# A change to a kernel

A Trainium2 kernel in raw Bass. Each change is traced through the code before it is run; then its result is given, and at the end why.

## The inputs

From the reference program:

~~~python
D_MODEL = 1024
BATCH = 1
SEQ = 1024
DEPTH = 2
DEC_BATCH = 8
DEC_SEQ = 4
PAST_LEN = 8192
PAGE_SIZE = 128
MIX_W = D_MODEL
N_MIXERS = 4
BRANCH_W = MIX_W // N_MIXERS
S5_CH = 16
S5_GROUPS = BRANCH_W // S5_CH
S5_STATE = 64
HGRN_HEADS = 4
HGRN_DK = 64
HGRN_DV = BRANCH_W // HGRN_HEADS
MLSTM_HEADS = 4
MLSTM_DH = BRANCH_W // MLSTM_HEADS
RET_HEADS = 4
RET_DK = 32
RET_DV = BRANCH_W // RET_HEADS
ROPE_BASE = 10000.0
CHUNK = 64
EPS = 1e-6
LOGI_PAD = -1e30
PROJ_SIZES = (
    BRANCH_W, BRANCH_W,
    HGRN_HEADS * HGRN_DK, HGRN_HEADS * HGRN_DK, BRANCH_W, BRANCH_W,
    BRANCH_W, BRANCH_W, BRANCH_W, BRANCH_W, MLSTM_HEADS, MLSTM_HEADS, BRANCH_W,
    RET_HEADS * RET_DK, RET_HEADS * RET_DK, BRANCH_W, BRANCH_W,
)
D_IN = sum(PROJ_SIZES)
kernel_name = 'hymba_style_s5_hgrn2_mlstm_retnet_step'
~~~

The reference program's inputs, by name, type and shape:

~~~text
x_prompt: float32 [1, 1024, 1024]
x_sample: float32 [8, 4, 1024]
state_s5_re: float32 [2, 8, 16, 64]
state_s5_im: float32 [2, 8, 16, 64]
state_hgrn: float32 [2, 8, 4, 64, 64]
state_mlstm_C: float32 [2, 8, 4, 64, 64]
state_mlstm_n: float32 [2, 8, 4, 64]
state_mlstm_m: float32 [2, 8, 4]
state_ret: float32 [2, 8, 4, 32, 64]
norm_w: float32 [2, 1024]
w_in: float32 [2, 1024, 3592]
w_out: float32 [2, 1024, 1024]
final_norm_w: float32 [1024]
s5_lambda_re: float32 [2, 16, 64]
s5_lambda_im: float32 [2, 16, 64]
s5_B_re: float32 [2, 16, 64, 16]
s5_B_im: float32 [2, 16, 64, 16]
s5_C_re: float32 [2, 16, 16, 64]
s5_C_im: float32 [2, 16, 16, 64]
s5_D: float32 [2, 256]
s5_log_dt: float32 [2, 16]
s5_w_glu: float32 [2, 256, 256]
hgrn_lb_logits: float32 [2, 256]
mlstm_b_i: float32 [2, 4]
mlstm_b_f: float32 [2, 4]
~~~

## The kernel

This version passes the check below. Parts that the changes do not touch are left out, as marked.

~~~python
from contextlib import ExitStack
import numpy as np
import concourse.bass as bass
from concourse import mybir
F32 = mybir.dt.float32
F32R = mybir.dt.float32r
U8 = mybir.dt.uint8
ALU = mybir.AluOpType
ACT = mybir.ActivationFunctionType
AX = mybir.AxisListType.X
P = 128
D = 1024
KT = D // P
SEQ, DEPTH, NB, DSEQ = 1024, 2, 8, 4
PAST = 8192
HALF = SEQ // 2
TS = NB * DSEQ
W = HALF + TS
WP = HALF + P
CH = 128
NCH = HALF // CH
WC = 264
D_IN = 3592
EPS = 1e-6
BLOCKS = [
# ... lines 26 to 33 left out
BLOCK = {b[0]: b for b in BLOCKS}
# ... lines 35 to 39 left out
    def inc(self, key):
        assert key in self.value and key not in self.fired, (self.name, key)
        self.fired.add(key)
        return self.sem, self.unit
    def at(self, key):
        return self.sem, self.value[key]
# ... lines 46 to 48 left out
    def inc(self):
        self.n += 1
        return self.sem, 1
    def now(self):
        return self.sem, self.n
class Bank:
    def __init__(self, nc, ctx, name, uses, tensor):
        self.t = tensor
        self.full = Signal(nc, ctx, name + "_full", uses)
        self.free = Signal(nc, ctx, name + "_free", uses)
    def claim(self, pe, key):
        i = self.full.keys.index(key)
        if i:
            pe.wait_ge(*self.free.at(self.full.keys[i - 1]))
# ... lines 63 to 75 stand in the diff
        return out
    a, b = groups(a), groups(b)
    out, i, j = [], 0, 0
    while i < len(a) or j < len(b):
        if j >= len(b) or (i < len(a) and i * len(b) <= j * len(a)):
            out += a[i]
            i += 1
# ... lines 83 to 88 stand in the diff
def make_plan(parts):
    passes = range(2 * DEPTH)
    def project(n, br, after=None):
        out, late = [], []
        for b in BLOCKS:
            if b[0][:2] == br and br in parts:
                ks = pieces_of_block(n, b[0])
                for k in ks:
                    out += [(("proj", n, b[0]), ("mm", k))] + late
                    if long_piece(k):
                        out += [(("proj", n, b[0]), ("mm2", k))]
                    late = [(("proj", n, b[0]), ("take", k))]
                late += (after or {}).get(b[0], [])
        return out + late
    def mix(n, br):
        if br not in parts:
            return []
        cs, out = range(NCH + n % 2), []
        if br == "hg":
            out += [((br, n, 0), x) for x in ("A0", "AX", "A1")]
            for c in cs:
                more = c + 1 in cs
                out += [((br, n, c), "B0")]
                out += [((br, n, c + 1), "A0")] * more
                out += [((br, n, c), "P")]
                out += [((br, n, c + 1), "AX")] * more
                out += [((br, n, c), "Q")]
                out += [((br, n, c - 1), "D")] * (c > 0)
                out += [((br, n, c), "I")] * (c == NCH)
                out += [((br, n, c), "C")]
                out += [((br, n, c + 1), "A1")] * more
                out += [((br, n, c), "N")]
                out += [((br, n, c), "S")] * (c == NCH)
            out += [((br, n, cs[-1]), "D")]
            return out
        for c in cs:
            out.append(((br, n, c), "B0"))
            if c:
                out.append(((br, n, c - 1), "D"))
            out += [((br, n, c), "I")] * (c == NCH)
            out += [((br, n, c), "C"), ((br, n, c), "N")]
            out += [((br, n, c), "S")] * (c == NCH)
        return out + [((br, n, cs[-1]), "D")]
    def norm(n):
        return [(("norm", n), t) for t in range(NCH + n % 2)]
# ... lines 134 to 169 stand in the diff
                plan += [(("last",), (1, b, t)) for b in range(4)] + done[NCH + t:NCH + t + 1]
    return plan
# ... lines 172 to 177 left out
CONST = {}
# ... lines 179 to 183 left out
    first = np.ones(W + TS, np.float32)
    first[0:HALF:CH] = 0
    first[HALF::DSEQ] = 0
    parts = {
        "ident": np.eye(P),
        "reset": np.broadcast_to(first, (P, W + TS)),
        "causal": t >= p,
        "cneg": np.where(t >= p, 0.0, -1e30),
        "causal_s": same & tri,
# ... lines 193 to 199 left out
    at, cols = 0, []
    for k, a in parts.items():
        a = np.asarray(a, np.float32)
        full = np.zeros((P, a.shape[1]), np.float32)
# ... lines 204 to 216 left out
    for half in range(2):
# ... lines 218 to 225 left out
def trunk_kernel(nc, inp, out, parts=("hg", "ml", "rt", "s5")):
    plan = make_plan(parts)
    ctx = ExitStack()
    with ctx:
        def sb(name, shape, dt=F32):
            return ctx.enter_context(nc.sbuf_tensor(name, shape, dt))
        def signal(name, keys, unit=1):
            return Signal(nc, ctx, name, keys, unit)
        def tiles_of(n):
            return range(NCH + n % 2)
        def chunk_len(c):
            return CH if c < NCH else TS
# ... lines 238 to 243 left out
        final_tiles = [("final", t) for t in range(2 * NCH + 1)]
# ... lines 245 to 247 left out
        pieces = [part[1] for s, part in plan if s[0] == "proj" and part[0] == "mm"]
        out_pieces = [k for s in steps if s[0] == "out" for k in outs_of(s[1])]
        w_loads, proj_uses = [], []
        for s, part in plan:
# ... lines 252 to 265 left out
        bank_of = {k: i % 3 for i, k in enumerate(proj_uses)}
        wslot = {k: i % 2 for i, k in enumerate(w_loads)}
# ... lines 268 to 281 left out
        for s, part in plan:
# ... lines 283 to 314 left out
        psum = ctx.enter_context(nc.psum_tensor("psum", [P, 8, 512], F32))
        PB = [Bank(nc, ctx, f"proj{i}", [k for k in proj_uses if bank_of[k] == i], psum[:, i, :]) for i in range(3)]
# ... lines 317 to 326 left out
        with nc.sbuf_tensor("tail_x", [P, 2 * D], F32) as tail_x:
# ... lines 328 to 330 left out
        wraw = sb("wraw", [P, 2, KT, WC])
# ... lines 332 to 335 left out
        mixT = sb("mixT", [P, 10, W])
        xo = sb("xo", [P, 3, 256])
        th = sb("th", [P, 2, 512])
# ... lines 339 to 351 left out
        small = sb("small", [P, 64])
# ... lines 353 to 378 left out
        R1.at = 0
        hq, hk, hcum = R1.take(2 * W), R1.take(2 * W), R1.take(2 * W)
        hv, hgate = R1.take(5, 256), R1.take(5, 256)
        at = R1.at
        E = R1.take(10, 2 * CH)
        R1.at = at
        hf, hu = R1.take(2 * W), R1.take(2 * W)
        R1.at = 0
        rq, rk = R1.take(4, W), R1.take(W)
        rv, rgate = R1.take(5, 256), R1.take(5, 256)
        at = R1.at
        rtab, rtmp = R1.take(4, W), R1.take(2, HALF)
        R1.at = at
        xt, normw = R1.take(2, D), R1.take(D)
        mq, mk = R2.take(4, W), R2.take(2, W)
        mvv, mo, mgate = R2.take(5, 4, 65), R2.take(5, 256), R2.take(5, 256)
        ifc = R2.take(5, 8)
        rows = R2.take(5, W, rows=4)
        G_, SP_, M_, WK_, A_ = range(5)
        R2.at = 0
        cB, cBb, cCn, cCT = R2.take(2, 8, 16), R2.take(2, 8, 16), R2.take(2, 2, P), R2.take(2, 8, 16)
        cV, cW = R2.take(2, 8, 9, 16), R2.take(2, 8, 8, 16)
        cE = R2.take(2, 8, 64)
        at = R2.at
        ct = [R2.take(8 * 9 * 16) for _ in range(2)]
        R2.at = at
        cWT = R2.take(8, 2, P)
        cK = cW.rearrange("p r q s c -> p (r q s c)")[0:16, :].rearrange("p (g x) -> p g x", g=16)
        R2.at = 0
        ux, U = R2.take(2, W), R2.take(16, 72)
        sG = R2.take(2, 8, 64)
        at = R2.at
        sX, sE = R2.take(2, 8, 65), R2.take(2, 8, 64)
        R2.at = at
        yT = R2.take(2, W)
        R2.at = at + 8 * 65 * 2 + 1024
        sMx = R2.take(16 * P)
        sWT, sT = sMx.rearrange("p (q r x) -> p q r x", q=8, r=2), sMx.rearrange("p (g x) -> p g x", g=16)
        at = R2.at
        sV = R2.take(2, 8, P)
        R2.at = at
        stmp = [R2.take(8, 64) for _ in range(2)]
        R2.at = at
        yg = R2.take(2, W)
        R2.at = at + 2048
# ... lines 424 to 437 left out
        s5p = sb("s5p", [P, 2, 16, 9])
# ... lines 439 to 445 left out
        gate_of = {"hg": hgate, "rt": rgate, "ml": mgate}
        x1 = nc.dram_tensor("x1", (SEQ + TS, D), F32, kind="Internal").ap()
        x2 = nc.dram_tensor("x2", (SEQ + TS, D), F32, kind="Internal").ap()
        LAST = 2 * DEPTH - 1
        tail_rows = {NCH - 1 + i: tail_x[:, i * D:(i + 1) * D].rearrange("p (a x) -> p a x", a=2) for i in range(2)}
        for i in range(2):
            tail_rows[i] = hq2.rearrange("p a x -> p (a x)")[:, i * D:(i + 1) * D].rearrange("p (a x) -> p a x", a=2)
        tail_rows[2] = mixT[:, 2:4, 0:HALF]
        def tail_block(t, b):
            return tail_rows[t][0:chunk_len(t), b // 2, b % 2 * 256:b % 2 * 256 + 256]
        def tail_weights(b):
            if b < 2:
                return wraw[:, wslot[(LAST, "wo", b)], :, 0:256]
            return tail_w[:, hslot[(LAST, ("s5_x", "s5_g")[b - 2])], :, 0:256]
        def x_rows(x, n, t):
            return x[n % 2 * HALF + t * P:n % 2 * HALF + (t + 1) * P, :] if t < NCH else x[SEQ:SEQ + TS, :]
        def x_src(n, t):
            if n >= 2:
                return x_rows(x1, n, t)
            return x_rows(inp["x_prompt"][0], n, t) if t < NCH else inp["x_sample"].rearrange("b s d -> (b s) d")
# ... lines 466 to 469 left out
        params = signal("params", ["lb", "s5", "D"])
        nw_in = signal("nw_in", [s[1] for s in steps if s[0] == "norm"] + ["final"], 16)
        xt_in = [signal(f"xt_in{s}", [k for k in norm_tiles + final_tiles[:NCH] if tslot[k] == s], 16) for s in range(2)]
# ... lines 473 to 480 stand in the diff
        y_out = [signal(f"y_out{s}", [k for k in final_tiles[:NCH] if tslot[k] == s], 16) for s in range(2)]
        wr_in = [signal(f"wr_in{s}", [k for k in w_loads if wslot[k] == s], 16) for s in range(2)]
        whi_done = signal("whi_done", in_blocks)
        wlo_done = signal("wlo_done", [b + (g,) for b in in_blocks for g in range(4)])
        th_keys = [k for k in pieces if BLOCK[k[1]][4] == "av"]
        th_done = signal("th_done", th_keys)
# ... lines 487 to 489 left out
        rot_done = signal("rot_done", range(2 * DEPTH))
        ml_clear = signal("ml_clear", range(2 * DEPTH))
        tab_in = signal("tab_in", range(2 * DEPTH), 16)
        pool_done = Chain(nc, ctx, "pool_done")
        act_done = Chain(nc, ctx, "act_done")
        dve_done = Chain(nc, ctx, "dve_done")
# ... lines 496 to 533 left out
        set_dve = signal("set_dve", [s + (i,) for s in s5sets for i in ("E", "V", "W")])
# ... lines 535 to 549 left out
        def piece_psum(key):
# ... lines 551 to 558 stand in the diff
        def split_after(s, part):
# ... lines 560 to 573 left out
        def by_chunk(buf, j, at, ln, rows=slice(0, P)):
# ... lines 575 to 589 left out
        def _(sp):
            def load_x(k):
                n, t = k
                if k in final_tiles:
                    src = x_rows(x2, 0, t)
                else:
                    src = x_src(n, t)
                prev = before(all_tiles, k, 2)
                if prev is not None:
                    if prev in final_tiles:
                        sp.wait_ge(*y_out[tslot[prev]].at(prev))
                    else:
                        sp.wait_ge(*PB[bank_of[("norm",) + prev + (1,)]].full.at(("norm",) + prev + (1,)))
                sp.dma_start(xt[0:chunk_len(t), tslot[k], :], src).then_inc(*xt_in[tslot[k]].inc(k))
            def stored(n):
                for s in range(3):
# ... lines 606 to 612 stand in the diff
            sp.dma_start(dt_pairs, inp["s5_log_dt"].rearrange("l (q a) -> (l q) a", a=2)).then_inc(*row_in.inc("dt"))
            sp.dma_start(param_rows[0:16, 0, :], inp["s5_lambda_re"].rearrange("l (q a) p -> (l q) (a p)", a=2)).then_inc(*row_in.inc("re"))
            sp.dma_start(param_rows[0:16, 1, :], inp["s5_lambda_im"].rearrange("l (q a) p -> (l q) (a p)", a=2)).then_inc(*row_in.inc("im"))
# ... lines 616 to 630 left out
            for s, part in plan:
# ... lines 632 to 695 left out
                elif s[0] == "s5" and part == "s":
# ... lines 697 to 703 left out
                    for t in range(nt):
                        src = (Yall[16 * t:16 * t + 16, :].rearrange("p (g b) -> p g b", g=16) if t < 8
# ... lines 706 to 709 left out
                    if odd:
                        sp.wait_ge(*s5_rows.at(s + ("p",)))
                        for ri, nm in enumerate(("re", "im")):
                            sp.dma_start(out["d_s5_" + nm][l].rearrange("b (q a) p -> (b q) (a p)", a=2), state_rows[0:64, 1, ri, :]).then_inc(*s5_out.inc(s + (ri, "d")))
# ... lines 714 to 737 stand in the diff
                        load_x(("final", 0))
                        load_x(("final", 1))
# ... lines 740 to 810 left out
                elif s[0] == "final":
# ... lines 812 to 817 left out
                    for a in range(2) if part >= NCH else ():
                        t = part - NCH
                        dst = out["y_prompt"][0, part * P:(part + 1) * P, :] if t < NCH else out["y_sample"].rearrange("b s d -> (b s) d")
                        sp.wait_ge(*tail_done.at((t, a)))
                        sp.dma_start(dst[:, a * HALF:(a + 1) * HALF], tail_rows[t][0:chunk_len(t), a, :]).then_inc(*tail_out.inc((t, a)))
                elif s[0] == "last" and part == (0,) + LAST_ORDER[0]:
                    k = last_piece[(LAST, "s5_g")]
                    sp.wait_ge(*PB[bank_of[k]].full.at(k))
# ... lines 826 to 832 stand in the diff
        @block.gpsimd
        def _(pool):
            for v, x in ((epow[:, :], -0.5), (ST[:, :, :], 0.0), (STs[:, :, :], 0.0), (ssq[:, :], 0.0), (ssq_rest[:, :], 0.0), (mixT[:, :, :], 0.0), (hq2[:, :, :], 0.0), (D32[:, :, :], 0.0)):
# ... lines 836 to 839 left out
            def split_low():
                b = blocks.pop(0)
                prev = before(in_blocks, b, 2)
# ... lines 843 to 870 left out
                    nc.gpsimd.tensor_scalar(rs[0:T, :], mv[0:T, :, 1], EPS if s[0] == "rt" else 4 * EPS, 4.0,
                                            ALU.add, ALU.mult).then_inc(*pool_done.inc())
# ... lines 873 to 878 left out
        def _(act):
            act.wait_ge(*pool_setup.at("all"))
            blocks = list(in_blocks)
            def split_high():
                b = blocks.pop(0)
                prev = before(in_blocks, b, 2)
# ... lines 885 to 887 left out
                width = BLOCK[b[1]][2]
                nc.scalar.activation(whi[:, hslot[b], :, 0:width], wraw[:, wslot[b], :, 0:width], ACT.Copy).then_inc(*whi_done.inc(b))
            loads = list(w_loads[2:])
            def load_until(i):
                while loads and len(w_loads) - len(loads) <= i:
                    k = loads.pop(0)
                    prev = before(w_loads, k, 2)
                    if prev[1] == "wo":
                        act.wait_ge(*PB[bank_of[(prev[0], prev[2], tiles_of(prev[0])[-1])]].full.at((prev[0], prev[2], tiles_of(prev[0])[-1])))
# ... lines 897 to 902 stand in the diff
                tail = k in final_tiles[NCH:]
                prev = before(all_tiles, k, 2)
                if prev is not None:
# ... lines 906 to 936 left out
            def take_piece(k):
# ... lines 938 to 950 left out
                if kind == "av":
                    i = th_keys.index(k)
                    if i >= 2:
# ... lines 954 to 965 stand in the diff
                if name == "hg_f":
                    dsts = by_chunk(hf, k[2], at, ln)
                    for i, (dst, of) in enumerate(dsts):
                        nc.scalar.activation(dst, of(ps), ACT.Copy).then_inc(*(done if i == len(dsts) - 1 else act_done.inc()))
                elif name == "ml_q":
                    act.wait_ge(*ml_clear.at(n))
                    for par in range(2):
                        r = slice(par * 64, par * 64 + 64)
                        nc.scalar.activation(mq[r, 2 * k[2] + par, at:at + ln], ps[r, :], ACT.Copy).then_inc(
                            *(done if par else act_done.inc()))
# ... lines 976 to 984 stand in the diff
                    for a, e, tau, base in parts_:
                        size = HALF if base == 0 else TS
                        dst = ux[:, k[2], base:base + size].rearrange("p (t b) -> p t b", t=tau)[:, :, (a - base) // tau:(e - base) // tau]
# ... lines 988 to 994 stand in the diff
                    if t == 0:
                        if n:
                            ks = [k for k in th_keys if k[0] < n]
# ... lines 998 to 1195 left out
                elif s in mixes and part == "I":
                    act.wait_ge(*upd.full.at(s + ("inter",)))
                    r = 65 if s[0] == "ml" else 64
                    nc.scalar.activation(oT[0:r, :, :], upd.t[0:r, 0:128].rearrange("p (h t) -> p h t", h=4), ACT.Copy).then_inc(*upd.free.inc(s + ("inter",)))
                elif s in mixes and part == "D":
                    br, n, c = s
# ... lines 1202 to 1212 stand in the diff
        @block.vector
        def _(dve):
            keep_phase = []
            def settle():
                dve.wait_ge(*dve_done.now())
# ... lines 1218 to 1248 left out
            def take_piece(k):
# ... lines 1250 to 1255 left out
                if kind == "av":
                    dve.wait_ge(*th_done.at(k))
                    i = th_keys.index(k) % 2
                    if name == "hg_q":
                        v = th[:, i, 0:ln]
                        dsts = by_chunk(hq, k[2], at, ln)
                        for i, (dst, of) in enumerate(dsts):
                            nc.vector.scalar_tensor_tensor(dst, of(v), 1.0, of(ps), ALU.add, ALU.mult).then_inc(
                                *(bank.free.inc(k) if i == len(dsts) - 1 else dve_done.inc()))
                        return
# ... lines 1266 to 1274 stand in the diff
                dve.wait_ge(*tab_in.at(n))
                q = k[2] == 0
                a, b = rtmp[:, 0, 0:ln], rtmp[:, 1, 0:ln]
# ... lines 1278 to 1294 left out
            for s, part in plan:
                if s[0] == "norm":
# ... lines 1297 to 1302 left out
                    r = chunk_len(t)
                    for g in range(2):
                        u = ("norm", n, t, g)
# ... lines 1306 to 1316 stand in the diff
                            dve.wait_ge(*set_out.at(("s5set", n, 10)))
                        nc.vector.memset(mq, 0.0).then_inc(*dve_done.inc())
                        nc.vector.memset(mvv[:, :, :, 64:65], 1.0).then_inc(*ml_clear.inc(n))
                    if part[1] == (n, "rt_qk", 0, 0):
# ... lines 1321 to 1324 left out
                        nc.vector.memset(rq, 0.0).then_inc(*dve_done.inc())
# ... lines 1326 to 1332 stand in the diff
                    def cmul(o, a, b, t, u, conj=False, neg=False):
                        tt(t, a[0], b[0], ALU.mult)
                        tt(u, a[1], b[1], ALU.mult)
                        settle()
                        tt(o[0], t, u, ALU.subtract)
                        settle()
                        tt(t, a[0], b[1], ALU.mult)
                        tt(u, a[1], b[0], ALU.mult)
                        settle()
                        if neg:
                            nc.vector.scalar_tensor_tensor(o[1], t, -1.0, u, ALU.mult, ALU.subtract).then_inc(*dve_done.inc())
                        else:
                            tt(o[1], t, u, ALU.add)
                        settle()
# ... lines 1347 to 1430 left out
                    if part == "p3":
# ... lines 1432 to 1447 left out
                        keep_phase[:] = [s5_phase, (FR, FI)]
# ... lines 1449 to 1462 stand in the diff
                        settle()
# ... lines 1464 to 1466 left out
                        tt(cE[:, 0], cE[:, 0], t, ALU.mult)
# ... lines 1468 to 1487 stand in the diff
                        dve.wait_ge(*set_out.at(("s5set", 0, 10)))
                        dve.wait_ge(*set_zero.at(set_zero.keys[-1]))
                    k = last_piece[(n, "s5_x")]
# ... lines 1491 to 1495 left out
                elif s[0] == "s5" and part in ("w", "w2", "w3"):
                    n, l = s[1], s[1] // 2
                    odd = n % 2
# ... lines 1499 to 1862 left out
                elif s[0] == "last":
                    h, b, t = part
                    r = chunk_len(t)
                    bank = PB[bank_of[s + part]]
                    dve.wait_ge(*bank.full.at(s + part))
                    if h:
# ... lines 1869 to 1875 stand in the diff
                        nc.vector.tensor_tensor(v, v, bank.t[g * r:g * r + r, 0:w], ALU.add).then_inc(*(bank.free.inc(s + part) if g == 3 or t < NCH else dve_done.inc()))
                elif s[0] == "final":
                    dve.wait_ge(*nw_in.at("final"))
                    scale_rows(("final", part))
        @block.tensor
        def _(pe):
# ... lines 1882 to 1887 left out
            for s, part in plan:
# ... lines 1889 to 1900 left out
                elif s[0] == "proj" and part[0] in ("mm", "mm2"):
# ... lines 1902 to 1904 left out
                    for k in [part[1]]:
                        bank = PB[bank_of[k]]
                        if part[0] == "mm":
                            bank.claim(pe, k)
                        if part[0] == "mm" and k == [q for q in pieces if q[:2] == b][0]:
                            for t in tiles_of(n):
                                for g in range(2):
                                    u = ("norm", n, t, g)
                                    pe.wait_ge(*PB[bank_of[u]].free.at(u))
# ... lines 1914 to 1919 stand in the diff
                                    _, c0, ln = piece_psum(k)
                                    c = slice(c0, c0 + ln)
# ... lines 1922 to 1928 stand in the diff
                            mm.then_inc(*bank.full.inc(k))
                elif s[0] == "s5set" and part == "e":
# ... lines 1931 to 2125 left out
                            mm = nc.tensor.matmul(scores.t[p0:p0 + dk, 0 if br == "rt" else h // 2, :], kT[0:T, h * dk:(h + 1) * dk], vexp[h % 2],
                                                  start=True, stop=True)
# ... lines 2128 to 2147 left out
                        mm = nc.tensor.matmul(o, stt[0:T, h, 0:T], v(h), start=br == "ml", stop=True)
# ... lines 2149 to 2186 left out
                elif s[0] == "last":
                    h, b, t = part
                    if part == (0,) + LAST_ORDER[0]:
                        pe.wait_ge(*aux.free.at([k for k in aux_keys if k[0] == "ml" and k[-1] == "mixed"][-1]))
                    if part == (1, 0, 0):
# ... lines 2192 to 2198 stand in the diff
                    kts = (6, 7, 0, 1) if h else (2, 3, 4, 5)
                    for kt in kts:
# ... lines 2201 to 2205 left out
                elif s[0] == "out":
                    n, k = s[1], part
                    if k == outs_of(n)[0]:
                        if s5n:
                            pe.wait_ge(*s5_dve.at(("s5", n, "mixed")))
                        done = [k for k in aux_keys if k[0] not in ("s5set", "params") and k[1] <= n]
# ... lines 2212 to 2244 left out
    inp = {k: nc.dram_tensor("in_" + k, a.shape, mybir.dt.from_np(a.dtype), kind="ExternalInput").ap() for k, a in arrays.items()}
# ... lines 2246 to 2249 left out
~~~

## The check

Each version is built for the chip and then run in the instruction-level simulator with its race detector on. The run must end, and the outputs must be finite and agree with the reference within bounds. A version can fail by a data race, a semaphore race, a deadlock, NaN or inf, wrong values, a read of memory that it has not written, or a refusal by the build. The simulator fills memory that was never written with NaN and refuses most reads of bytes that still belong to an earlier tile.

## Change 1, to the kernel above

~~~diff
--- before.py
+++ after.py
@@ -63,13 +63,13 @@
 def pieces_of_block(n, name):
     odd = n % 2
     kinds = ([(j, m) for j in range(2) for m in range(1 + odd)] if BLOCK[name][3] == "ch"
-             else [(t,) for t in range(NCH + odd)])
+             else [(t,) for t in [NCH] * odd + list(range(NCH))])
     return [(n, name) + k for k in kinds]
 def weave(a, b):
     def groups(steps):
         out = []
         for x in steps:
-            if out and (x[0][0] == "final" or x[1] in ("A0", "AX", "A1", "P", "Q", "N", "u", "store") or x[1] is None or isinstance(x[1], tuple) and x[1][0] == "take"):
+            if out and (x[0][0] == "final" or x[1] in ("A0", "AX", "A1", "P", "Q", "N", "u", "store", "e2", "e3", "b", "va", "vb", "wa", "wb") or x[1] is None or isinstance(x[1], tuple) and x[1][0] == "take"):
                 out[-1].append(x)
             else:
                 out.append([x])
@@ -83,6 +83,13 @@
         else:
             out += b[j]
             j += 1
+    return out
+def spread(a, b):
+    at = [i for i, x in enumerate(a) if isinstance(x[1], tuple) and x[1][0] != "take"]
+    out = []
+    for i, x in enumerate(a):
+        out.append(x)
+        out += [y for j, y in enumerate(b) if at[j * len(at) // len(b)] == i]
     return out
 def long_piece(k):
     return BLOCK[k[1]][3] == "ch" and k[0] % 2 == 0
@@ -134,36 +141,54 @@
     def outs(n):
         return [(("out", n), (n, b, t)) for b in range(4) for t in range(NCH + n % 2)]
     def s5set(l):
-        return [(("s5set", l), x) for x in ("e", "v", "w", "s")] if "s5" in parts else []
+        return [(("s5set", l), x) for x in ("e", "e2", "e3", "b", "va", "vb", "wa", "wb", "w", "s")] if "s5" in parts else []
     def s5(n, stages):
         return [(("s5", n), x) for x in stages] if "s5" in parts else []
+    def s5_beside(n):
+        todo = project(n + 1, "hg")
+        out = s5(n, "w")
+        def upto(name, count):
+            while todo and count:
+                count -= todo[0][1][0] != "take" and todo[0][0][2] == name
+                out.append(todo.pop(0))
+        upto("hg_f", 4)
+        upto("hg_i", 2 if n % 2 == 0 else 3)
+        out.append((("hgpre", n + 1), None))
+        out.extend(s5(n, "y"))
+        upto("hg_q", 4)
+        out.extend(s5(n, "s"))
+        upto("hg_g", 1)
+        out.extend(s5(n, "g"))
+        upto("hg_g", 3 if n % 2 == 0 else 2)
+        return out + s5(n, "z") + todo
     first = norm(0)
     if "s5" in parts:
         first = [(("s5set", 0), "p"), first[0], (("s5set", 0), "p2"), first[1], (("s5set", 0), "p3")] + first[2:]
     head = mix(0, "hg")
     k = head.index((("hg", 0, 0), "B0")) if head else 0
-    plan = first + weave(project(0, "hg", {"hg_f": [(("hgpre", 0), None)]}), s5set(0)[:2]) + head[:k] + s5set(0)[2:]
+    plan = first + spread(project(0, "hg", {"hg_f": [(("hgpre", 0), None)]}), s5set(0)[:-2]) + head[:k] + s5set(0)[-2:]
     head = head[k:]
     filler = []
     for n in passes:
         plan += weave(head, filler + project(n, "ml", {"ml_ifg": [(("mlpre", n), None)]}))
         plan += [(("mlpre", n), "store")] if "ml" in parts else []
-        plan += weave(mix(n, "ml"), project(n, "rt"))
+        beside = project(n, "rt")
+        for t in range(NCH) if n + 1 not in passes and beside else ():
+            k = beside.index((("proj", n, "rt_v"), ("mm", (n, "rt_v", t))))
+            beside.insert(k + 1, (("final",), t))
+        plan += weave(mix(n, "ml"), beside)
         half = project(n, "s5", {"s5_x": s5(n, "u")})
         if n + 1 in passes:
             plan += weave(mix(n, "rt"), half + norm(n + 1))
-            plan += weave(s5(n, "wysgz"), project(n + 1, "hg", {"hg_f": [(("hgpre", n + 1), None)]}))
+            plan += s5_beside(n)
             head = mix(n + 1, "hg")
-            filler = weave(outs(n), s5set(1)) if n == 0 else outs(n)
+            filler = spread(outs(n), s5set(1)) if n == 0 else outs(n)
         else:
             done = [(("final",), t) for t in range(2 * NCH + 1)]
             a = [(("last",), (0,) + k) for k in LAST_ORDER]
             m = mix(n, "rt")
             k = m.index((("rt", n, NCH), "I")) if m else 0
-            early = []
-            for i in range(6):
-                early += done[i:i + 1] * (i < NCH) + a[i:i + 1]
-            plan += weave(m[:k], half + early)
+            plan += weave(m[:k], half + a[:6])
             plan += s5(n, "w") + a[6:9] + s5(n, ["w2"]) + a[9:12] + s5(n, ["w3"]) + a[12:15] + m[k:k + 1] + s5(n, "ys") + m[k + 1:] + a[15:17]
             plan += s5(n, "g") + a[17:18] + s5(n, "z") + a[18:]
             for t in range(NCH + 1):
@@ -473,8 +498,8 @@
         ssq_done = signal("ssq_done", all_tiles)
         rstd_done = signal("rstd_done", all_tiles)
         h_done = signal("h_done", norm_tiles + final_tiles[:NCH])
-        tail_in = signal("tail_in", range(NCH + 1), 16)
-        tail_w_in = signal("tail_w_in", (2, 3), 16)
+        tail_in = [signal(f"tail_in{t}", [t], 16) for t in range(NCH + 1)]
+        tail_w_in = {b: signal(f"tail_w_in{b}", [b], 16) for b in (2, 3)}
         tail_done = signal("tail_done", [(t, a) for t in range(NCH + 1) for a in range(2)])
         tail_out = signal("tail_out", [(t, a) for t in range(NCH + 1) for a in range(2)], 16)
         hhi_done = signal("hhi_done", [k + (g,) for k in norm_tiles for g in range(2)])
@@ -551,8 +576,15 @@
             if BLOCK[key[1]][3] == "ch":
                 c0, width = (0, HALF) if key[0] % 2 == 0 else ((0, HALF // 2), (HALF // 2, W - HALF // 2))[key[3]]
                 return PB[bank_of[key]].t[:, 0:width], c0, width
-            lo, hi = (0, P) if key[2] < NCH else (P - TS, P)
-            return PB[bank_of[key]].t[lo:hi, 0:BLOCK[key[1]][2]], key[2], hi - lo
+            return PB[bank_of[key]].t[:, 0:BLOCK[key[1]][2]], key[2], P if key[2] < NCH else TS
+        def tiled(key):
+            return BLOCK[key[1]][3] == "tok" and key[2] == NCH
+        def columns(key, lo, hi):
+            if not tiled(key):
+                return [(PB[bank_of[key]].t[:, lo:hi], slice(0, hi - lo))]
+            w = BLOCK[key[1]][2] // 4
+            cuts = [(g, max(lo, g * w), min(hi, (g + 1) * w)) for g in range(4)]
+            return [(PB[bank_of[key]].t[TS * g:TS * g + TS, a - g * w:b - g * w], slice(a - lo, b - lo)) for g, a, b in cuts if a < b]
         def before(keys, key, back=1):
             i = keys.index(key)
             return keys[i - back] if i >= back else None
@@ -606,7 +638,7 @@
                     ks = [k for k in out_pieces if k[0] <= n and oslot[k] == s]
                     sp.wait_ge(*xo_out[s].at(ks[-1]))
             def tail_load(t):
-                sp.dma_start(tail_rows[t][0:chunk_len(t)], x_src(LAST, t).rearrange("p (a x) -> p a x", a=2)).then_inc(*tail_in.inc(t))
+                sp.dma_start(tail_rows[t][0:chunk_len(t)], x_src(LAST, t).rearrange("p (a x) -> p a x", a=2)).then_inc(*tail_in[t].inc(t))
             def norm_weights(n):
                 src = inp["final_norm_w"] if n == "final" else inp["norm_w"][n // 2]
                 sp.dma_start(normw[:, :], src.rearrange("(o d) -> o d", o=1).broadcast_to([P, D])).then_inc(*nw_in.inc(n))
@@ -714,24 +746,22 @@
                             sp.dma_start(out["p_s5_" + nm][l, 0].rearrange("(q a) p -> q (a p)", a=2), state_rows[0:8, 2, ri, :]).then_inc(*s5_out.inc(s + (ri, "p")))
                 elif s[0] == "norm":
                     n = s[1]
-                    if part == 0:
-                        if n >= 1:
-                            sp.wait_ge(*rot_done.at(n - 1))
-                        if n >= 2:
-                            stored(n - 2)
-                        if n:
-                            norm_weights(n)
-                            load_x((n, 0))
-                            load_x((n, 1))
-                    elif part + 1 in tiles_of(n):
+                    if part and part + 1 in tiles_of(n):
                         load_x((n, part + 1))
                 elif s[0] == "proj" and part == ("mm", pieces_of_block(*s[1:])[0]):
                     n = s[1]
+                    if s[2] == "s5_x" and n + 1 in range(2 * DEPTH):
+                        sp.wait_ge(*rot_done.at(n))
+                        if n:
+                            stored(n - 1)
+                        norm_weights(n + 1)
+                        load_x((n + 1, 0))
+                        load_x((n + 1, 1))
                     if s[2] == "ml_ifg" and n % 2:
                         if n // 2:
                             sp.wait_ge(*pre_dve.at(("mlpre", n - 2, 0)))
                         sp.dma_start(m0[:, :], inp["state_mlstm_m"][n // 2].rearrange("b h -> h b")).then_inc(*m_in.inc(n // 2))
-                    if s[1:] == (LAST, "s5_x"):
+                    if s[1:] == (LAST, "rt_v"):
                         sp.wait_ge(*rot_done.at(LAST))
                         stored(LAST - 1)
                         norm_weights("final")
@@ -826,7 +856,7 @@
                     tail_load(NCH - 1)
                     tail_load(NCH)
                     for b in (2, 3):
-                        sp.dma_start(tail_weights(b), inp["w_out"][LAST // 2][:, b * 256:(b + 1) * 256].rearrange("(k p) c -> p k c", p=P)).then_inc(*tail_w_in.inc(b))
+                        sp.dma_start(tail_weights(b), inp["w_out"][LAST // 2][:, b * 256:(b + 1) * 256].rearrange("(k p) c -> p k c", p=P)).then_inc(*tail_w_in[b].inc(b))
             for sgl in [*y_out, tail_out, ss_out, ps_out, m_out, s5_out]:
                 if sgl.fired:
                     sp.wait_ge(*sgl.at(sgl.keys[-1]))
@@ -897,6 +927,9 @@
                     else:
                         act.wait_ge(*whi_done.at(prev))
                         act.wait_ge(*wlo_done.at(prev + (3,)))
+                        sample = prev + (NCH,)
+                        if sample in pieces:
+                            act.wait_ge(*PB[bank_of[sample]].full.at(sample))
                     src, width = weight_columns(k)
                     nc.scalar.dma_start(wraw[:, wslot[k], :, 0:width], src.rearrange("(k p) c -> p k c", p=P)).then_inc(*wr_in[wslot[k]].inc(k))
             def square_sum(k):
@@ -954,12 +987,14 @@
                         act.wait_ge(*PB[bank_of[th_keys[i - 2]]].free.at(th_keys[i - 2]))
                     v = th[:, i % 2, 0:ln]
                     if name == "ml_ifg":
-                        if at == 0:
-                            act.wait_ge(*ml_clear.at(n))
-                        nc.scalar.activation(ifc[0:ln, at, :], ps[:, 0:8], ACT.Copy).then_inc(*act_done.inc())
-                        ps = ps[:, 8:264]
+                        act.wait_ge(*ml_clear.at(n))
+                        nc.scalar.activation(ifc[0:ln, at, :], columns(k, 0, 8)[0][0], ACT.Copy).then_inc(*act_done.inc())
                     if BLOCK[name][3] == "tok":
-                        v = th[0:ln, i % 2, 0:256]
+                        *some, last = columns(k, *((8, 264) if name == "ml_ifg" else (0, 256)))
+                        for src, c in some:
+                            nc.scalar.activation(th[0:ln, i % 2, c], src, ACT.Tanh, scale=0.5).then_inc(*act_done.inc())
+                        nc.scalar.activation(th[0:ln, i % 2, last[1]], last[0], ACT.Tanh, scale=0.5).then_inc(*th_done.inc(k))
+                        return
                     nc.scalar.activation(v, ps, ACT.Tanh, scale=0.5).then_inc(*th_done.inc(k))
                     return
                 done = bank.free.inc(k)
@@ -976,9 +1011,14 @@
                 elif name == "ml_k":
                     nc.scalar.activation(mk[:, k[2], at:at + ln], ps, ACT.Copy, scale=0.125).then_inc(*done)
                 elif name == "ml_v":
+                    if tiled(k):
+                        for h, (src, _) in enumerate(columns(k, 0, 256)):
+                            nc.scalar.activation(mvv[0:ln, at, h, 0:64], src, ACT.Copy).then_inc(*(done if h == 3 else act_done.inc()))
+                        return
                     nc.scalar.activation(mvv[0:ln, at, :, 0:64], ps.rearrange("p (h v) -> p h v", h=4), ACT.Copy).then_inc(*done)
                 elif name == "ml_o":
-                    nc.scalar.activation(mo[0:ln, at, :], ps, ACT.Tanh, scale=0.5).then_inc(*done)
+                    for src, c in columns(k, 0, 256):
+                        nc.scalar.activation(mo[0:ln, at, c], src, ACT.Tanh, scale=0.5).then_inc(*(done if c.stop == 256 else act_done.inc()))
                 elif name == "s5_x":
                     hi = min(at + ln, HALF)
                     parts_ = [(at, hi, 8, 0)] + [(HALF, W, DSEQ, HALF)] * (at + ln > HALF)
@@ -988,7 +1028,8 @@
                         nc.scalar.activation(dst, ps[:, a - at:e - at].rearrange("p (b t) -> p t b", t=tau), ACT.Copy).then_inc(
                             *(done if a == parts_[-1][0] else act_done.inc()))
                 elif name in ("hg_i", "rt_v"):
-                    nc.scalar.activation((hv if name == "hg_i" else rv)[0:ln, at, :], ps, ACT.Copy).then_inc(*done)
+                    for src, c in columns(k, 0, 256):
+                        nc.scalar.activation((hv if name == "hg_i" else rv)[0:ln, at, c], src, ACT.Copy).then_inc(*(done if c.stop == 256 else act_done.inc()))
             for s, part in plan:
                 if s[0] == "norm":
                     n, t = s[1], part
@@ -1202,11 +1243,14 @@
                     T = chunk_len(c)
                     mk_ = s + ("mixed",)
                     act.wait_ge(*aux.full.at(mk_))
+                    if c == NCH and br == "ml":
+                        k = (n, "rt_g", NCH)
+                        act.wait_ge(*PB[bank_of[k]].full.at(k))
                     nc.scalar.activation(mixT[:, mix_rows(br, n)[0]:mix_rows(br, n)[1] + 1, cols(c)],
                                          aux.t[:, 0:256].rearrange("p (j t) -> p j t", j=2)[:, :, 0:T], ACT.Copy).then_inc(*aux.free.inc(mk_))
                 elif s[0] == "final":
                     if part == 0:
-                        for k in th_keys[-2:]:
+                        for k in [k for k in th_keys if k[0] == LAST and k[1][:2] in ("hg", "ml")][-2:]:
                             act.wait_ge(*PB[bank_of[k]].free.at(k))
                     for t in {0: (0, 1), NCH - 1: ()}.get(part, (part + 1,) if part < NCH else (part,)):
                         square_sum(("final", t))
@@ -1266,9 +1310,10 @@
                     if name == "s5_g":
                         v, dst = th[:, i, 0:ln], mixT[:, k[2], at:at + ln]
                     else:
-                        v, dst = th[0:ln, i, 0:256], gate_of[name[:2]][0:ln, at, :]
-                    if name == "ml_ifg":
-                        ps = ps[:, 8:264]
+                        for src, c in columns(k, *((8, 264) if name == "ml_ifg" else (0, 256))):
+                            nc.vector.scalar_tensor_tensor(gate_of[name[:2]][0:ln, at, c], th[0:ln, i, c], 1.0, src, ALU.add, ALU.mult).then_inc(
+                                *(bank.free.inc(k) if c.stop == 256 else dve_done.inc()))
+                        return
                     nc.vector.scalar_tensor_tensor(dst, v, 1.0, ps, ALU.add, ALU.mult).then_inc(*bank.free.inc(k))
                     return
                 dve.wait_ge(*bank.full.at(k))
@@ -1306,11 +1351,13 @@
                         bank = PB[bank_of[u]]
                         dve.wait_ge(*hhi_done.at((n, t, g)))
                         c = slice(t * P, t * P + r)
+                        if t == NCH:
+                            nc.vector.tensor_copy(mixT[:, 4 * g:4 * g + 4, HALF:W], bank.t.rearrange("p (k c) -> p k c", k=4)[:, :, 0:r]).then_inc(*dve_done.inc())
                         nc.vector.tensor_tensor(hlo[:, 4 * g:4 * g + 4, c], bank.t.rearrange("p (k c) -> p k c", k=4)[:, :, 0:r],
                                                 hhi[:, 4 * g:4 * g + 4, c].bitcast(F32), ALU.subtract).then_inc(*bank.free.inc(u))
                 elif s[0] == "proj" and part[0] == "mm":
                     n = s[1]
-                    if part[1] == (n, "ml_ifg", 0):
+                    if part[1] == pieces_of_block(n, "ml_ifg")[0]:
                         if n:
                             dve.wait_ge(*y_done.at([m for m in mixes if m[1] < n and m[0] == "ml"][-1]))
                         if s5n and n < 2:
@@ -1326,7 +1373,7 @@
                         settle()
                 elif s[0] == "proj" and part[0] == "take":
                     take_piece(part[1])
-                elif s[0] == "s5set" and part in ("p", "p2", "p3", "e", "v"):
+                elif s[0] == "s5set" and part in ("p", "p2", "p3", "e", "e2", "e3", "b", "va", "vb", "wa", "wb"):
                     l = s[1]
                     def tt(o, a, b, op):
                         nc.vector.tensor_tensor(o, a, b, op).then_inc(*dve_done.inc())
@@ -1449,14 +1496,17 @@
                         continue
                     (zr, zi), (fr, fi) = keep_phase
                     ly = slice(8 * l, 8 * l + 8)
-                    if part == "e":
-                        nc.vector.tensor_copy(cE[:, 0, :, 0], zr[:, ly]).then_inc(*dve_done.inc())
-                        nc.vector.tensor_scalar(cE[:, 1, :, 0], zi[:, ly], -1.0, None, ALU.mult).then_inc(*dve_done.inc())
-                        settle()
-                        for k in (1, 2, 4, 8, 16, 32):
+                    if part in ("e", "e2", "e3"):
+                        if part == "e":
+                            nc.vector.tensor_copy(cE[:, 0, :, 0], zr[:, ly]).then_inc(*dve_done.inc())
+                            nc.vector.tensor_scalar(cE[:, 1, :, 0], zi[:, ly], -1.0, None, ALU.mult).then_inc(*dve_done.inc())
+                        settle()
+                        for k in {"e": (1, 2, 4), "e2": (8, 16), "e3": (32,)}[part]:
                             t, u = (x[:, 0:8 * k].rearrange("p (s k) -> p s k", k=k) for x in ct)
                             cmul((cE[:, 0, :, k:2 * k], cE[:, 1, :, k:2 * k]), (cE[:, 0, :, 0:k], cE[:, 1, :, 0:k]),
                                  tuple(cE[:, i, :, k - 1:k].broadcast_to([P, 8, k]) for i in range(2)), t, u)
+                        if part != "e3":
+                            continue
                         t, u = (x[:, 0:512].rearrange("p (s k) -> p s k", k=64) for x in ct)
                         tt(t, cE[:, 0], cE[:, 0], ALU.mult)
                         tt(u, cE[:, 1], cE[:, 1], ALU.mult)
@@ -1468,20 +1518,22 @@
                         tt(cE[:, 1], cE[:, 1], t, ALU.mult)
                         settle()
                         nc.vector.memset(small[0:1, 57:58], 0.0).then_inc(*set_dve.inc(s + ("E",)))
-                    elif part == "v":
+                    elif part == "b":
                         dve.wait_ge(*set_in.at(s + (5,)))
                         t, u = (x[:, 0:128].rearrange("p (q c) -> p q c", c=16) for x in ct)
                         o1 = lambda v, w: v.rearrange("p (q o) -> p q o", o=1).broadcast_to([P, 8, w])
                         cmul((cBb[:, 0], cBb[:, 1]), (o1(fr[:, ly], 16), o1(fi[:, ly], 16)), (cB[:, 0], cB[:, 1]), t, u)
                         dve.wait_ge(*aux.free.at(s + ("C",)))
-                        pj = lambda i, lo, hi: s5p[:, i, ly, lo:hi].rearrange("p q (j o) -> p q j o", o=1).broadcast_to([P, 8, hi - lo, 16])
-                        cc_ = lambda v, k: v.rearrange("p q (o c) -> p q o c", o=1).broadcast_to([P, 8, k, 16])
-                        t, u = (x[:, :].rearrange("p (q j c) -> p q j c", j=9, c=16) for x in ct)
-                        cmul((cV[:, 0], cV[:, 1]), (pj(0, 0, 9), pj(1, 0, 9)), (cc_(cCT[:, 0], 9), cc_(cCT[:, 1], 9)), t, u, neg=True)
-                        nc.vector.memset(small[0:1, 57:58], 0.0).then_inc(*set_dve.inc(s + ("V",)))
-                        t, u = (x[:, 0:1024].rearrange("p (q j c) -> p q j c", j=8, c=16) for x in ct)
-                        cmul((cW[:, 0], cW[:, 1]), (pj(0, 0, 8), pj(1, 0, 8)), (cc_(cBb[:, 0], 8), cc_(cBb[:, 1], 8)), t, u)
-                        nc.vector.memset(small[0:1, 57:58], 0.0).then_inc(*set_dve.inc(s + ("W",)))
+                    else:
+                        h = slice(0, 4) if part[1] == "a" else slice(4, 8)
+                        lh = slice(8 * l + h.start, 8 * l + h.stop)
+                        K, dst, src = (9, cV, cCT) if part[0] == "v" else (8, cW, cBb)
+                        pj = lambda i: s5p[:, i, lh, 0:K].rearrange("p q (j o) -> p q j o", o=1).broadcast_to([P, 4, K, 16])
+                        cc_ = lambda v: v.rearrange("p q (o c) -> p q o c", o=1).broadcast_to([P, 4, K, 16])
+                        t, u = (x[:, 0:64 * K].rearrange("p (q j c) -> p q j c", j=K, c=16) for x in ct)
+                        cmul((dst[:, 0, h], dst[:, 1, h]), (pj(0), pj(1)), (cc_(src[:, 0, h]), cc_(src[:, 1, h])), t, u, neg=part[0] == "v")
+                        if part[1] == "b":
+                            nc.vector.memset(small[0:1, 57:58], 0.0).then_inc(*set_dve.inc(s + ("V" if part[0] == "v" else "W",)))
                 elif s[0] == "s5" and part == "u":
                     n = s[1]
                     if s == s5n[0]:
@@ -1869,7 +1921,7 @@
                         u = s + (0, b, t)
                         dve.wait_ge(*PB[bank_of[u]].free.at(u))
                     else:
-                        dve.wait_ge(*tail_in.at(t))
+                        dve.wait_ge(*tail_in[t].at(t))
                     for g in range(4 if t == NCH else 1):
                         w = 64 if t == NCH else 256
                         v = tail_block(t, b)[:, g * w:(g + 1) * w]
@@ -1914,6 +1966,12 @@
                         for kt in range(*((0, 4) if part[0] == "mm" else (4, KT)) if long_piece(k) else (KT,)):
                             if kt % 2 == 0 and k == pieces_of_block(*b)[0]:
                                 pe.wait_ge(*wlo_done.at(b + (kt // 2,)))
+                            if tiled(k):
+                                width = BLOCK[b[1]][2] // 4
+                                for g in range(4):
+                                    mm = nc.tensor.matmul(bank.t[TS * g:TS * g + TS, 0:width], mixT[:, kt, HALF:W], wraw[:, wslot[b], kt, g * width:(g + 1) * width],
+                                                          start=kt == 0, stop=kt == KT - 1)
+                                continue
                             for x, w in ((hhi, whi), (hhi, wlo), (hlo, whi)):
                                 first, last = kt == 0 and w is whi and x is hhi, kt == KT - 1 and x is hlo
                                 if BLOCK[b[1]][3] == "ch":
@@ -1922,7 +1980,7 @@
                                     mm = nc.tensor.matmul(bank.t[:, 0:c.stop - c.start], w[:, sl, kt, k[2] * P:(k[2] + 1) * P], x[:, kt, c],
                                                           start=first, stop=last)
                                 else:
-                                    c = slice(k[2] * P, k[2] * P + P) if k[2] < NCH else slice(W - P, W)
+                                    c = slice(k[2] * P, k[2] * P + P)
                                     width = BLOCK[b[1]][2]
                                     mm = nc.tensor.matmul(bank.t[:, 0:width], x[:, kt, c], w[:, sl, kt, 0:width], start=first, stop=last)
                         if kt == KT - 1:
@@ -2192,7 +2250,7 @@
                         pe.wait_ge(*s5_dve.at(("s5", LAST, "mixed")))
                         pe.wait_ge(*aux.free.at([k for k in aux_keys if k[0] == "rt" and k[-1] == "mixed"][-1]))
                     if h == 0:
-                        pe.wait_ge(*(wr_in[wslot[(LAST, "wo", b)]].at((LAST, "wo", b)) if b < 2 else tail_w_in.at(b)))
+                        pe.wait_ge(*(wr_in[wslot[(LAST, "wo", b)]].at((LAST, "wo", b)) if b < 2 else tail_w_in[b].at(b)))
                     bank = PB[bank_of[s + part]]
                     bank.claim(pe, s + part)
                     r, wo = chunk_len(t), tail_weights(b)
~~~

### Trace

1. The diff in order.
- `pieces_of_block`: odd "tok" blocks now run [4,0,1,2,3].
- `weave`/`spread`: grouping and placement only.
- `s5set`: parts e,v,w,s become e,e2,e3,b,va,vb,wa,wb,w,s.
- `s5_beside`: places s5(n) stages among hg pieces of n+1.
- Last pass: final 0..3 placed after rt_v mm 0..3.
- `tail_in`, `tail_w_in`: one semaphore per key.
- `piece_psum`, `tiled`, `columns`: sample tile read as four 32-partition groups.
- SP: norm weights and xt loads move to the first s5_x piece, final loads to the first rt_v piece.
- ACT: weight reload waits for the sample piece; takes loop over columns; ml D waits for rt_g; final 0 waits on other th keys.
- DVE: sample h copied to mixT rows 0..7, columns 512..543; gate takes loop; s5set arithmetic cut up.
- PE: sample tok pieces multiply mixT by wraw.

2. PE geometry. `bank.t[TS * g:TS * g + TS, 0:width]` gives partitions 0,32,64,96, with width 64 or, for ml_ifg, 66. The stationary operand is [128,32], the moving one [128,64] or [128,66], both F32. `start=kt == 0` occurs once per g. Does g=1 clear g=0's bits? The Trainium skill's PSUM page puts the zero region at bank times written quadrants, so the four groups are independent. At kt=7 the last mm is g=3, which carries `bank.full`. MATMULs complete in program order, so all four groups have landed.

3. Column arithmetic. For ml_ifg, lo=8, hi=264, w=66: cuts are [8,66), [66,132), [132,198), [198,264); destinations [0,58), [58,124), [124,190), [190,256). The last has `c.stop == 256` and fires free or th_done once. `columns(k, 0, 8)[0][0]` is group 0, columns 0..8. For width 256 the four are 64 each, and ml_v's four heads match them. An untiled piece returns one entry with stop 256. Each DVE gate take has one SBUF tensor input (th) and one PSUM input, so neither the two-PSUM rule nor the SBUF quadrant hazard applies.

4. Who writes mixT[:,0:8,512:544] before PE reads it? DVE `tensor_copy` at t==NCH, g=0 rows 0..3, g=1 rows 4..7. The following `tensor_tensor` fires `bank.free.inc(u)`, and VectorE is a strict FIFO. PE, before the first piece of each block, waits `PB[bank_of[u]].free.at(u)` for every t and g. Odd passes only have `NCH` pieces, and `norm(n)` includes t=4 exactly there. The read is of written bytes.

5. Do those bytes survive until rt_g's sample piece? Writers:
- ml D at c=4 writes its mix rows; the new wait on `(n, "rt_g", NCH)` full holds it if rt_g is the last tok block. The steps of s5 are "ch": its s5_g take uses `k[2], at:at+ln`.
- s5_g take writes rows 0,1 only after its own full, later in PE order than the rt pieces.
- rt D comes after project rt in the plan.
- hg D at c=4 runs before the ml and rt pieces. The rows come from `mix_rows(br, n)`, left out. mixT has ten rows, the function takes n, and `tail_rows[2] = mixT[:, 2:4, 0:HALF]` is loaded in the last pass while hg results must be alive for kts 2..5. That agrees with hg using rows 8,9 on odd passes, outside 0..7.

6. Even passes beside the new copy: norm(1) and norm(3) run before s5 z of passes 0 and 2. Pass 0 pieces cover `(0, HALF)`, so the s5_g gate stops at column 512. The z body is left out; only a full-width write there would reach 512..543. Earlier odd outs, reading sample columns, precede the norm transposes on PE, whose full must come before DVE's copy.

7. Does ml D's wait deadlock? Groups of mix ml in an odd pass: 5 B0, 5 D, 1 I, 5 C, 1 S = 17. The last D needs j ≥ 14·16/17, so j=14 of about 14 rt groups. rt_g's sample is the first of rt_g's five, near j=9. It is issued by PE before, with earlier takes already in ACT and DVE order. No cycle.

8. Weight reload: `prev + (NCH,)` names a tok piece such as (1,"hg_i",4). wraw is now read directly by PE, and the wait on its full protects the slot against the DMA. Could ACT wait before PE can run it? The call sites of `load_until` are left out. The sample piece is now first in its block, so a call at block start needs only an already reachable matmul: its bank's previous user has its take earlier, since `late` delays by one piece and three banks rotate. A call placed a block earlier would hang; the printed lines do not show one.

9. s5_beside. For n=0, hg of 1 is odd: hg_f has 4 pieces, hg_i 5. upto("hg_f",4) stops on f's fourth mm; upto("hg_i",2) emits take of the third f, i mm 4, take of last f, i mm 0. hgpre therefore follows all f takes. For n=1, hg_f is mm,mm2,mm,mm2 = 4 and hg_i takes 3. The tail `+ todo` emits the rest, so no piece is lost if names follow in that order; any other order delays stages but keeps pieces.

10. spread: project(0,"hg") has 16 non-take tuples, b has 8, positions 0,2,..,14; outs(0) has 16, b has 10, positions 0,1,3,4,6,8,9,11,12,14. Each b item appears once, in order, and `s5set(0)[-2:]` is w,s.

11. s5set arithmetic. Doublings 1,2,4 | 8,16 | 32 equal the old list; e2 and e3 start with `settle()`. For va: h 0..4, K=9, scratch 64·9=576 of 1152; dst [P,4,9,16], sources broadcast to the same. vb fires V, wb fires W, and b writes cBb with settled cmul before wa. Other engines' handling of the removed "v" is not printed; set_dve keys E, V, W still fire once.

12. SP moves. At the first s5_x piece of n, rot_done(n) comes from rt takes earlier in the DVE plan. xt occupies R1 from 5280 to 7328 and normw to 8352, over rtab/rtmp, free after rotation, and above rv/rgate which end at 5280. `stored(n - 1)` equals the old n-2 for norm n. For finals, outs(2) were stored in pass 3's filler, so x2 rows are complete.

13. th under final 0. Finals sit among rt_v pieces. If square sums use th as scratch, the last readers are ml takes, exactly the two awaited; rt_g tanh follows on ACT. For final 4..8 the DVE adds of "last" follow every s5_g take in DVE order, so waiting for those results covers th.

14. The per-key tail semaphores remove shared counts among DMAs in flight, the hazard on the Trainium skill's DMA page. Printed users are all indexed; tail_done and tail_out are unchanged.

15. Weighing: no printed line yields a race, a cycle or a wrong number. The riskiest new access is PE's read of mixT columns 512..543 and raw weights, closed by the norm bank free wait, by ml D's wait on rt_g, and by the reload's wait on the sample's full. Residual risk lies in the unseen `load_until` calls and `at == 0` style conditions. The forecast is a pass.

Verdict before the run: it passes the check (chance of passing: 75 in 100).

### Result

The version passed the check. It also gave the right result on a Trainium2 chip.

## Why change 1 passed

A near version failed with a semaphore race:

~~~text
SemaphoreRace: DVE (I-7974) waits for semaphore $125 tail_in >= 64, which can be met by SP (I-662) (incremented it to 64) and also by SP (I-663) (incremented it to 80): on hardware the wait may pass after either.
~~~

From that version to this one:

~~~diff
--- before.py
+++ after.py
@@ -499,6 +499,6 @@
         rstd_done = signal("rstd_done", all_tiles)
         h_done = signal("h_done", norm_tiles + final_tiles[:NCH])
-        tail_in = signal("tail_in", range(NCH + 1), 16)
-        tail_w_in = signal("tail_w_in", (2, 3), 16)
+        tail_in = [signal(f"tail_in{t}", [t], 16) for t in range(NCH + 1)]
+        tail_w_in = {b: signal(f"tail_w_in{b}", [b], 16) for b in (2, 3)}
         tail_done = signal("tail_done", [(t, a) for t in range(NCH + 1) for a in range(2)])
         tail_out = signal("tail_out", [(t, a) for t in range(NCH + 1) for a in range(2)], 16)
@@ -639,5 +639,5 @@
                     sp.wait_ge(*xo_out[s].at(ks[-1]))
             def tail_load(t):
-                sp.dma_start(tail_rows[t][0:chunk_len(t)], x_src(LAST, t).rearrange("p (a x) -> p a x", a=2)).then_inc(*tail_in.inc(t))
+                sp.dma_start(tail_rows[t][0:chunk_len(t)], x_src(LAST, t).rearrange("p (a x) -> p a x", a=2)).then_inc(*tail_in[t].inc(t))
             def norm_weights(n):
                 src = inp["final_norm_w"] if n == "final" else inp["norm_w"][n // 2]
@@ -857,5 +857,5 @@
                     tail_load(NCH)
                     for b in (2, 3):
-                        sp.dma_start(tail_weights(b), inp["w_out"][LAST // 2][:, b * 256:(b + 1) * 256].rearrange("(k p) c -> p k c", p=P)).then_inc(*tail_w_in.inc(b))
+                        sp.dma_start(tail_weights(b), inp["w_out"][LAST // 2][:, b * 256:(b + 1) * 256].rearrange("(k p) c -> p k c", p=P)).then_inc(*tail_w_in[b].inc(b))
             for sgl in [*y_out, tail_out, ss_out, ps_out, m_out, s5_out]:
                 if sgl.fired:
@@ -1922,5 +1922,5 @@
                         dve.wait_ge(*PB[bank_of[u]].free.at(u))
                     else:
-                        dve.wait_ge(*tail_in.at(t))
+                        dve.wait_ge(*tail_in[t].at(t))
                     for g in range(4 if t == NCH else 1):
                         w = 64 if t == NCH else 256
@@ -2251,5 +2251,5 @@
                         pe.wait_ge(*aux.free.at([k for k in aux_keys if k[0] == "rt" and k[-1] == "mixed"][-1]))
                     if h == 0:
-                        pe.wait_ge(*(wr_in[wslot[(LAST, "wo", b)]].at((LAST, "wo", b)) if b < 2 else tail_w_in.at(b)))
+                        pe.wait_ge(*(wr_in[wslot[(LAST, "wo", b)]].at((LAST, "wo", b)) if b < 2 else tail_w_in[b].at(b)))
                     bank = PB[bank_of[s + part]]
                     bank.claim(pe, s + part)
~~~

The easiest place to break is the tail reload. On SP, `tail_load(NCH - 1)` and `tail_load(NCH)` stand back to back, and no wait orders the first load's completion before the second's increments. In the near version both loads count on one `tail_in`, which has five keys in steps of 16: tile 3 owns 64 and tile 4 owns 80. DVE's `dve.wait_ge(*tail_in.at(t))` for tile 3 waits for 64. The message says that this wait can be met by I-662, reaching 64, or by I-663, reaching 80.

The rule is in the message and in the Trainium skill's DMA page: completion is not FIFO, and two DMAs in flight on one semaphore can fill each other's count. DVE could then add into tile 3's rows before they have landed.

The passing line is `tail_in = [signal(f"tail_in{t}", [t], 16) for t in range(NCH + 1)]`, with `tail_in[t].inc(t)` and `tail_in[t].at(t)`. Each semaphore then has one increment of 16 and a wait for 16, so only that tile's load can meet it. `tail_w_in` is split by `b` likewise; the message does not name it.

The kernel before the change also shared `tail_in` and passed. `LAST_ORDER` and the loads of tiles 0 to 2 are left out, so what protected it there is not shown.

The trace in hindsight. The forecast was right. Step 14 decided the point that the near run tests: "remove shared counts among DMAs in flight". Step 15 ranked the mixT and raw-weight reads as riskiest instead.

Step 5 is false in "hg D at c=4 runs before the ml and rt pieces": `weave(head, filler + project(n, "ml"` puts hg D at c=4 beside the ml pieces; it precedes all the rt pieces, but not all the ml pieces.

Step 5's rows 8 and 9 for hg, step 6's z body, step 8's `load_until` calls and step 13's square-sum scratch rested on left-out lines or inference. The pass settles that none of them fails this check, and the chip run gave the right result. It does not show which unseen line closes each.

To carry over. When DMA loads issued back to back share one semaphore and a consumer waits for the earlier load's count, check that a later load's increments cannot meet that wait; one semaphore per load in flight closes it.
